# Sparse-attention and gated-MLP layer step for prompt and decode tokens

A Trainium2 kernel in Tile, and a series of changes to it. Each change is traced through the code, then its result is given.

The kernel runs one layer for 1,024 prompt tokens and 8 decode tokens: normalisation, projections, attention over compressed, selected and window keys, a gated spatial branch, a merge and the output projection. Work is written as Python generators given to `plan.add` with a rank; each emits instructions and yields until a tile or a condition is ready. Most large products split fp32 operands into a high and a low `float32r` part and accumulate in PSUM banks of the tags `mm`, `st`, `pv` and `mx`, while the vector, scalar and GpSimd engines do the elementwise work. The filler `stream(jobs)` walks a job list with streamed weight chunks and keeps intermediate tiles in the `th` slots of region `u`. Semaphores and slot waits follow from the tile accesses, so the order in which the generators emit instructions decides which value a read sees.

## The inputs

The reference program's inputs, by name, type and shape:

~~~text
x_prompt: float32 [1, 1024, 1024]
x_sample: float32 [8, 1, 1024]
cache_k_cmp: float32 [1, 80, 128, 2, 64]
cache_v_cmp: float32 [1, 80, 128, 2, 64]
cache_k_slc: float32 [1, 80, 128, 2, 64]
cache_v_slc: float32 [1, 80, 128, 2, 64]
cache_k_win: float32 [1, 8, 512, 2, 64]
cache_v_win: float32 [1, 8, 512, 2, 64]
page_table: int32 [8, 8]
c_prompt: float32 [1, 1024]
c_sample: float32 [8, 1024]
w_ada: float32 [1, 1024, 3072]
b_ada: float32 [1, 3072]
norm_g: float32 [1, 1024]
w_in: float32 [1, 1024, 5400]
q_norm_g: float32 [1, 64]
k_norm_g: float32 [1, 64]
cmp_pos_k: float32 [1, 32, 64]
cmp_pos_v: float32 [1, 32, 64]
w_cmp_k: float32 [1, 64, 64]
w_cmp_v: float32 [1, 64, 64]
vnorm_g: float32 [1, 512]
vnorm_b: float32 [1, 512]
w_s: float32 [1, 4, 128, 128]
b_s: float32 [1, 4, 128]
w_br_a: float32 [1, 512, 1024]
w_br_b: float32 [1, 512, 1024]
w_out: float32 [1, 1024, 1024]
~~~

## The kernel

This version passes the check below. Parts that the changes do not touch are left out, as marked.

~~~python
from contextlib import ExitStack
import numpy as np
import concourse.bass as bass
import concourse.tile as tile
from concourse import mybir
from concourse._compat import with_exitstack
F32 = mybir.dt.float32
FR = mybir.dt.float32r
BF = mybir.dt.bfloat16
I32 = mybir.dt.int32
AF = mybir.ActivationFunctionType
OP = mybir.AluOpType
AX = mybir.AxisListType
PSUM = bass.MemoryType.PSUM
T, D, S = 1024, 1024, 8
NT = T // 128
NK = D // 128
TT = T + S
PIECES = [(0, 344), (344, 344), (688, 344)]
NEG = -1e30
EPS = 1e-6
POS_S = 1024
class Pack:
    def __init__(self):
        self.cols, self.parts, self.n = {}, [], 0
    def put(self, name, x):
        x = np.asarray(x, np.float32)
        x = x.reshape(x.shape[0], -1)
        full = np.zeros((128, x.shape[1]), np.float32)
        full[:x.shape[0]] = x
        self.cols[name] = (self.n, self.n + x.shape[1])
        self.parts.append(full)
        self.n += x.shape[1]
    def array(self):
        return np.concatenate(self.parts, 1)
# ... lines 36 to 73 left out
class Plan:
    TICK, BUSY = 3413.0, 3060
    LATE = {"pe": 196.0, "dve": 127.0, "act": 170.0, "pool": 100.0}
    def __init__(self):
        self.free, self.bus, self.slots, self.rings, self.seen = {}, 0.0, {}, {}, {}
        self.columns, self.streams, self.last = {}, [], 0.0
    def tile(self, pool, uid, shape, dtype, name, bufs=1):
        t = pool.tile(shape, dtype, name=name, tag=name, bufs=bufs)
        n = self.rings.get((uid, name), 0)
        self.rings[uid, name] = n + 1
        self.slots[t.tensor.name] = (uid, name, n % bufs)
        return t
    def slot_free(self, uid, name, bufs):
        key = uid, name, self.rings.get((uid, name), 0) % bufs
        return max([x[2] + 60.0 for x in self.seen.get(key, ())] + [0.0])
    def box(self, ap):
        stride, n = ap.ap[0]
        p, lo = divmod(ap.offset, stride) if stride else (0, ap.offset)
        dims = [(abs(s), c) for s, c in ap.ap[1:] if c > 1]
        hi = lo + 1 + sum((c - 1) * s for s, c in dims)
        row = dims[0][0] if len(dims) > 1 else 0
        inner = hi - lo - (dims[0][1] - 1) * row if row else 0
        return self.slots.get(ap.tensor.name), (p, p + n, lo, hi, row if inner < row else 0, inner)
    @staticmethod
    def meet(x, y):
        if x[0] >= y[1] or y[0] >= x[1] or x[2] >= y[3] or y[2] >= x[3]:
            return False
        if x[4] and y[4] and x[4] != y[4] or not (x[4] or y[4]):
            return True
        row = x[4] or y[4]
        a, b = ((z[2] % row, z[2] % row + (z[5] if z[4] else z[3] - z[2])) for z in (x, y))
        return a[1] > row or b[1] > row or a[0] < b[1] and b[0] < a[1]
    def after(self, ap, writes_only, engine=None):
        slot, box = self.box(ap)
        t = 0.0
        for w, other, end, who in self.seen.get(slot, ()):
            if (w or not writes_only) and self.meet(box, other):
                if not who == engine == "pe":
                    t = max(t, end + (60.0 if engine in (None, "pe") else 0.0))
        return t
# ... lines 114 to 121 left out
    def cold(self, t):
        return self.columns.get(int(t // self.TICK) - 1, 0.0) < self.BUSY
# ... lines 124 to 182 left out
    def add(self, gen, rank, filler=False):
        self.streams.append([rank, gen, 0.0, None, filler])
# ... lines 185 to 204 left out
def nsa_gmlp_step(ctx: ExitStack, tc: tile.TileContext, a: dict):
# ... lines 206 to 209 left out
    class Region:
        def __init__(self, name, side):
            self.pool, self.name = tc.alloc_tile_pool(name=name, bufs=1, side=side), name
        def tile(self, shape, dtype, name, bufs=1):
            return plan.tile(self.pool, self.name, shape, dtype, name, bufs)
        def release(self):
            self.pool.release()
    def region(name, side):
        return Region(name, side)
    psum = ctx.enter_context(tc.tile_pool(name="psum", bufs=2, space=PSUM))
    ctx.enter_context(tc.manual_schedule())
    def bank(tag):
        return plan.tile(psum, "psum", [128, 512], F32, tag, 2)
    def bank_free(tag):
        return plan.slot_free("psum", tag, 2)
    turn = [0]
    def any_bank(tags):
        turn[0] += 1
        return bank(tags[turn[0] % len(tags)])
    def dma(out, in_):
        sp.dma_start(out, in_)
    def rows(name, n, m=128):
        return bass.AP(tensor=a[name].tensor, offset=a[name].offset, ap=[[0, m], [1, n]])
    def consts(pack, tile_, name, p=128):
        lo, hi = pack.cols[name]
        return tile_[:p, lo:hi]
    const = region("const", "left")
    main = const.tile([128, MAIN.n], F32, name="main")
    def K(name, p=128):
        return consts(MAIN, main, name, p)
    ident = K("ident")
    ident_bf = const.tile([128, 128], BF, name="ident_bf")
    ident4 = const.tile([128, 4, 128], BF, name="ident4")
    tri_bf = const.tile([128, 128], BF, name="tri_bf")
    far_bf = const.tile([128, 128], BF, name="far_bf")
    minus_half = const.tile([128, 16], F32, name="minus_half")
    gates = const.tile([128, NT + 1, 24], F32, name="gates")
    wck = const.tile([128, 2, 128], F32, name="wck")
    pem = const.tile([128, 2], F32, name="pem")
    poolT = const.tile([128, 2, 32], F32, name="poolT")
    hreg = region("h", "left")
    hh = hreg.tile([128, NK, TT], FR, name="hh")
    hl = hreg.tile([128, NK, TT], FR, name="hl")
    vreg = region("v", "left")
    v1 = vreg.tile([128, NT, 2, 2, 65], F32, name="v1")
    dram = ctx.enter_context(tc.tile_pool(name="dram", bufs=1, space=bass.MemoryType.DRAM))
    def spill(name, shape):
        return dram.tile(shape, F32, name=name)
# ... lines 258 to 260 left out
    def rsqrt(out, x, scale, n, p=128):
        dve.tensor_scalar(out, x, scale, EPS, op0=OP.mult, op1=OP.add)
        pool.tensor_tensor(out, out, minus_half[:p, :n], op=OP.pow)
    def split(hi, lo, x, engine=None):
        act.activation(hi, x, AF.Copy)
        (engine or dve).tensor_tensor(lo, x, hi.bitcast(F32), op=OP.subtract)
    nreg = region("n", "right")
    new = nreg.tile([S, 4, 128], F32, name="new")
    qs = nreg.tile([S, 4, 2, 64], F32, name="qs")
# ... lines 270 to 272 left out
    WBUFS = 10
    ready, ready_keys, used = {}, set(), [0]
    def weights(todo):
        raws, j = [], 0
        while j < len(todo):
            while len(raws) < min(j + (8 if todo[len(raws) - 1][0][0] == "ada" else 4), len(todo)):
                n = len(raws)
                at, tag, bufs = (p0, "araw", 4) if n % 2 and todo[n][0][0] == "ada" else (rawreg, "graw", 4)
                raws.append(at.tile([128, 512], F32, name=tag, bufs=bufs))
# ... lines 282 to 285 left out
            w = [tcw.tile([128, 512], FR, name=x, bufs=WBUFS) for x in ("gh", "gl")]
# ... lines 287 to 291 left out
    hx = p0.tile([128, NK, TT], F32, name="hx")
    def token_slice(i):
        return (slice(i * 128, i * 128 + 128), 128) if i < NT else (slice(T, TT), S)
    ORDER = [0, 1, 2, 3, NT, 4, 5, 6, 7]
    xts = {}
    def x_load(j):
        if j <= NT:
            i = ORDER[j]
            xts[i] = p0.tile([128, D], F32, name="xt", bufs=4)
            dma(xts[i][:token_slice(i)[1]], a["x"][token_slice(i)[0], :])
    def x_turned(first):
        x_load(first + 2)
        for j in range(first, NT + 1, 2):
# ... lines 305 to 308 left out
            ss = p0.tile([128, 2], F32, name="xss", bufs=4)
# ... lines 310 to 325 left out
    mod = p0.tile([128, 16, 10], F32, name="mod")
    mA = p0.tile([128, NK, 10], F32, name="mA")
    mB = mod[:, 0:8, :]
    hs = tcw.tile([128, NK, 40], FR, name="hs")
    cs = tcw.tile([128, NK, 42], FR, name="cs")
    bT = p0.tile([128, 24], F32, name="bT")
    ngT = p0.tile([128, NK], F32, name="ngT")
    turned = set()
    def turn_mod(q, b):
        yield b
        mrow = p0.tile([9, 512], F32, name="mrow")
# ... lines 337 to 349 left out
    def modulation():
# ... lines 351 to 369 left out
        for n in range(len(half) + 1):
            if n < len(half):
# ... lines 372 to 375 left out
                t[n] = p0.tile([128, 4, 128], F32, name="ht", bufs=2)[:, :, :m]
# ... lines 377 to 397 left out
    def ada_slices(qs_):
        return [(("ada", q, k), a["w_ada"][k, :, q * 512:q * 512 + 512], 512) for q in qs_ for k in range(NK)]
    pk = rawreg.tile([128, PACK1.n], F32, name="pk")
    pe2 = rawreg.tile([32, 2, 128], F32, name="pe2")
    cT = p0.tile([128, NK, 9], F32, name="cT")
# ... lines 403 to 408 left out
    def rope_tab(which):
        c = top.tile([128, NT + 1, 2, 64], F32, name="rt")
# ... lines 411 to 437 left out
    def fold(i, p, n):
        if i < NT:
            return p, 128
        t = tcw.tile([S, 512], F32, name="st0")
        act.activation(t[:, :n], p[32:40, :n], AF.Copy)
        dve.tensor_tensor(t[:, :n], t[:, :n], p[:S, :n], op=OP.add)
        return t, S
    def pool_rows(i, rows_, j):
        b = bank("mx")
        pe.matmul(b[:, 0:4], lhsT=rows_, rhs=consts(PACK1, pk, "pool4"), start=True, stop=True)
        dve.tensor_scalar(poolT[:, j, i * 4:i * 4 + 4], b[:, 0:4], pem[:, j:j + 1], None, op0=OP.add)
    def norm_rope(p, m, i, nh, t, final, done, x=None):
        if x is None:
            x = top.tile([128, 512], F32, name="nx", bufs=3)
        y = tcw.tile([128, 512], F32, name="ny", bufs=2)
        st = top.tile([128, 16], F32, name="nst", bufs=3)
# ... lines 454 to 472 left out
    def vg_post(i, p, done):
        p, m = fold(i, p, 408)
        vt = tcw.tile([128, 512], F32, name="ny", bufs=2)
# ... lines 476 to 493 left out
    def k_post(i, p, done):
        yield lambda: "k" in tabs
        p, m = fold(i, p, 384)
        kn = top.tile([128, 384], F32, name="kn", bufs=2) if i < NT else ks
# ... lines 498 to 511 left out
    def q_post(i, p, done):
        yield lambda: "q" in tabs
        p, m = fold(i, p, 512)
        x = top.tile([128, 512], F32, name="nx", bufs=3)
# ... lines 516 to 520 left out
    def gate_post(i, p, done):
        cols = slice(i * 512 - 2048, i * 512 - 1536)
        bg = top.tile([9, 512], F32, name="bg", bufs=2)
        dma(bg, bass.AP(tensor=a["b_gate"].tensor, offset=a["b_gate"].offset + cols.start, ap=[[0, 9], [1, 512]]))
        g = top.tile([9, 512], F32, name="gr", bufs=2)
# ... lines 526 to 531 left out
    def v_post(i, p, done):
        p, m = fold(i, p, 512)
        st = place["v"].tile([128, 16], F32, name="vst", bufs=2)
# ... lines 535 to 538 left out
        vn = place["v"].tile([128, 512], F32, name="vn", bufs=2)
# ... lines 540 to 546 left out
        t = tcw.tile([128, 512], F32, name="ny", bufs=2).rearrange("p (g t) -> p g t", g=4)[:, :, :n]
# ... lines 548 to 562 left out
    def after_proj(post, i, p, done):
        yield lambda: active[0] < 2
        active[0] += 1
        yield p
        yield from post(i, p, done)
        active[0] -= 1
# ... lines 569 to 579 left out
        def let_go(tag):
            live[tag] -= 1
# ... lines 582 to 633 left out
    class Chunk:
        def __init__(self, src, turn):
            self.src, self.n, self.own = src, src.shape[1], f"c{turn % 2}"
        def issue(self):
            self.raw = []
            for k in range(0, self.n, 4):
                r = late["u"].tile([128, 4, 128], F32, name="cr", bufs=2)
                dma(r, self.src[:, k:k + 4, :])
                self.raw.append(r)
        def split(self):
            self.hi = late["u"].tile([128, self.n, 128], FR, name=self.own + "h")
            self.lo = late["u"].tile([128, self.n, 128], FR, name=self.own + "l")
            for j, r in enumerate(self.raw):
                split(self.hi[:, 4 * j:4 * j + 4, :], self.lo[:, 4 * j:4 * j + 4, :], r)
    def ct_proj(hi, lo, xh, xl, pc, tags, got):
        t0, n = pc
        p = any_bank(tags)[:, :n]
        nk = hi.shape[1]
        j, last = 0, 3 * nk - 1
        for k in range(nk):
            for ww, x in ((hi, xh), (lo, xh), (hi, xl)):
                pe.matmul(p, lhsT=ww[:, k, :], rhs=x[:, k, t0:t0 + n], start=j == 0, stop=j == last)
                j += 1
                if j % 6 == 0:
                    if j > last:
                        got.append(p)
                    yield 0
    def stream(jobs):
        w = Chunk(jobs[0][0], 0)
        w.issue()
        yield w.raw[-1]
        w.split()
        for n, (_, body, when) in enumerate(jobs):
            if when is not None:
                yield when
            nxt = Chunk(jobs[n + 1][0], n + 1) if n + 1 < len(jobs) else None
            if nxt:
                nxt.issue()
            cut = nxt is None
            for j, t in enumerate(body(w)):
                if not cut and j >= 5 and plan.after(nxt.raw[-1], True) < plan.free["pe"]:
                    cut = True
# ... lines 676 to 679 left out
            w = nxt
            jobs_done[0] = n + 1
    def th_tile():
        return late["u"].tile([128, 344], F32, name="th", bufs=6)
    def gate_tanh(p, n):
        t = th_tile()[:, :n]
        act.activation(t, p, AF.Tanh, scale=0.5)
        return t
    def halves(h, l, x):
        act.activation(h, x, AF.Copy, scale=0.5)
        dve.scalar_tensor_tensor(l, x, 0.5, h.bitcast(F32), op0=OP.mult, op1=OP.subtract)
    FILL = ("mm",)
    ALL = ("mm", "st", "pv", "mx")
    mixed = []
    def u_body(g):
        def body(w):
            for pc in PIECES:
                sl = slice(pc[0], pc[0] + pc[1])
                got = []
                yield from ct_proj(w.hi, w.lo, hh, hl, pc, FILL, got)
                yield lambda: all(("v", i) in passed for i in range(pc[0] // 128, -(-sl.stop // 128)))
                t = th_tile()[:, :pc[1]]
                dve.tensor_tensor(t, xh[:, g, sl].bitcast(F32), xl[:, g, sl].bitcast(F32), op=OP.add)
                dve.tensor_tensor(t, t, got[0], op=OP.mult)
                mixed.append(t)
        return body
    def z_body(c, attn):
        def body(w):
            for pc in PIECES:
                sl = slice(pc[0], pc[0] + pc[1])
                got = []
                yield from ct_proj(w.hi, w.lo, hh, hl, pc, ALL if 1 in closed else FILL, got)
                t = gate_tanh(got[0], pc[1])
                dve.scalar_tensor_tensor(t, t, 1.0, got[0], op0=OP.add, op1=OP.mult)
                x = late["o"][:, c, sl] if attn else mixed.pop(0)
                dve.tensor_tensor(t, t, x, op=OP.mult)
                halves(xh[:, c, sl], xl[:, c, sl], t)
        return body
    m_d = [spill(f"m_d{c}", [128, TT]) for c in range(NK)]
    gated = []
    def gate_job(br, c):
        def body(w):
            if br == "a" and c == 0:
                open_merge()
            for pc in PIECES:
                got = []
                yield from ct_proj(w.hi, w.lo, hh, hl, pc, FILL if br == "b" else ALL, got)
                gated.append(gate_tanh(got[0], pc[1]))
        return body
    def merge_job(br, j):
        def body(w):
            for c in (2 * j, 2 * j + 1):
                for pc in PIECES:
                    sl = slice(pc[0], pc[0] + pc[1])
                    k4 = slice(c % 2 * 4, c % 2 * 4 + 4)
                    got = []
                    yield from ct_proj(w.hi[:, k4], w.lo[:, k4], xh, xl, pc, FILL if br == "b" else ALL, got)
                    t = gated.pop(0)
                    dve.scalar_tensor_tensor(t, t, 1.0, got[0], op0=OP.add, op1=OP.mult)
                    if br == "b":
                        dma(m_d[c][:, sl], t)
                    else:
                        pool.tensor_tensor(late["m"][:, c, sl], late["m"][:, c, sl], t, op=OP.add)
                if br == "a":
                    summed.append(c)
        return body
    summed = []
    jobs = []
    for g in range(4):
        jobs.append((a["w_u"][g], u_body(g), None))
        jobs.append((a["w_zb"][g], z_body(g, False), None))
    def merges(br):
        for j in range(4):
            for c in (2 * j, 2 * j + 1):
                jobs.append((a["w_g" + br][c], gate_job(br, c), None))
            jobs.append((a["w_br_" + br][j], merge_job(br, j), None))
    merges("b")
    jobs += [(a["w_za"][c], z_body(c, True), lambda c=c: c // 2 in closed) for c in range(4)]
    merges("a")
    def hand_over():
        yield lambda: all(("q", i) in passed for i in ORDER) and len(ready_keys) == len(slices)
        top.release()
        rawreg.release()
        late["u"] = region("u", "left")
        place["v"] = r = region("vx", "right")
        place["vgb"] = r.tile([128, 2, 512], F32, name="vgb")
        place["wsT"] = r.tile([128, 4, 128], F32, name="wsT")
        place["bsb"] = r.tile([128, 4, 128], F32, name="bsb")
        place["ws0"] = r.tile([128, 4], F32, name="ws0")
        dma(place["vgb"].rearrange("p a b -> p (a b)"), rows("vn_gb", 1024))
        dma(place["wsT"], a["wsT"])
        dma(place["bsb"].rearrange("p a b -> p (a b)"), rows("b_s", 512))
        dma(place["ws0"], rows("ws0", 4))
        for g in range(4):
            pool.affine_select(out=place["wsT"][:, g, :], in_=place["wsT"][:, g, :], pattern=[[1, 128]],
                               compare_op=OP.is_ge, fill=0.0, base=0, channel_multiplier=-1)
        plan.add(stream(jobs), 9, True)
    slices = ada_slices(range(4))
    for name, n, _ in P1:
# ... lines 779 to 787 left out
    plan.add(pem_rows(), 3)
    plan.go(until=lambda: len(h_ready) == NT + 1, slack=1500.0)
    p0.release()
    top = region("top", "right")
    rope = top.tile([128, NT + 1, 3, 32], F32, name="rope")
    gq = top.tile([128, 2, 64], F32, name="gq")
    ks = top.tile([S, 384], F32, name="ks")
    sreg = region("s", "left")
    xh = sreg.tile([128, 4, TT], FR, name="xh")
    xl = sreg.tile([128, 4, TT], FR, name="xl")
# ... lines 798 to 804 left out
    od = const.tile([128, 4, S], F32, name="od")
    def decode():
        pd = dreg.tile([128, PACKD.n], F32, name="pd")
        dma(pd, a["packd"])
        idx = dreg.tile([128, S], I32, name="idx")
        pg_i = dreg.tile([128, S], I32, name="pg_i")
        pg_f = dreg.tile([128, S], F32, name="pg_f")
        dma(pg_i, a["pages"])
        def KD(name, p=128):
            return consts(PACKD, pd, name, p)
        dve.tensor_copy(pg_f, pg_i)
        dve.tensor_scalar(idx, pg_f, 16.0, KD("jmod"), op0=OP.mult, op1=OP.add)
        def gather(name, s):
            t = dreg.tile([128, 8, 128], F32, name="gk", bufs=4)
            pool.indirect_dma_start(out=t.rearrange("p t c -> p (t c)"), out_offset=None, in_=a[name],
                                    in_offset=bass.IndirectOffsetOnAxis(ap=idx[:, s:s + 1], axis=0))
            return t
        def window(src, dst, newrow, s):
            t = dreg.tile([128, 512], F32, name="gw", bufs=2)
# ... lines 824 to 835 left out
        order = {"gk": [(f"cache_k_{x}", s) for s in range(S) for x in ("cmp", "slc")]
                 + [(f"cache_v_{x}", s) for x in ("cmp", "slc") for s in range(S)],
                 "gw": [(x, s) for x in ("w_k", "w_v") for s in range(S)]}
        def fetch(kind):
            while order[kind] and room[kind]:
                room[kind] -= 1
                what, s = order[kind].pop(0)
                if what == "w_k":
                    ahead[what, s] = window(a["cache_k_win"], a["s_k_win"], new[:, 1, :], s)
                elif what == "w_v":
                    ahead[what, s] = window(a["cache_v_win"], a["s_v_win"], new[:, 3, :], s)
                else:
                    ahead[what, s] = gather(what, s)
        def drop(kind, n=1):
            room[kind] += n
            fetch(kind)
        fetch("gk")
        fetch("gw")
        qpad = dreg.tile([128, 1088], FR, name="qpad")
        qall = dreg.tile([128, 64], F32, name="qall")
# ... lines 856 to 865 left out
        knT = dreg.tile([128, S], F32, name="knT")
# ... lines 867 to 870 left out
        def qp(s):
            return qpad[:, s * 128:s * 128 + 128]
        gsel = dreg.tile([64, 8, 3], F32, name="gsel")
        dg = dreg.tile([64, 32], F32, name="dg")
# ... lines 875 to 880 left out
        plT = dreg.tile([128, 2, S, 32], F32, name="plT")
        st2 = [bank("st"), bank("st")]
        def pooled(name, s):
            t = ahead.pop((name, s))
            yield t
            red = dreg.tile([128, 128], F32, name="red", bufs=2)
            dve.tensor_reduce(red, t.rearrange("p t c -> p c t"), op=OP.add, axis=AX.X)
            drop("gk")
            reds.append(red)
        def pooled_out(s, b):
            pe.matmul(b[:, s, :], lhsT=reds.pop(0), rhs=KD("pool32"), start=True, stop=True)
        reds = []
        def turn4(t, j0):
# ... lines 894 to 896 left out
            kh = dreg.tile([128, 512], FR, name="kh", bufs=2)
            kl = dreg.tile([128, 512], FR, name="kl", bufs=2)
# ... lines 899 to 902 left out
        def scores(dst, s, k):
            for x in k:
                pe.matmul(dst, lhsT=qp(s), rhs=x, start=s == 0 and x is k[0], stop=s == S - 1 and x is k[1])
        pb = bank("pv")[:, :256].rearrange("p (s c) -> p s c", s=S)
        prev = None
        for s in range(S):
            yield from pooled("cache_k_cmp", s)
            t = ahead.pop(("cache_k_slc", s))
            yield t
            k0 = turn4(t, 0)
            if prev is not None:
                scores(*prev)
            yield None
# ... lines 916 to 926 left out
        kch = dreg.tile([128, 512], FR, name="kh", bufs=2)
        kcl = dreg.tile([128, 512], FR, name="kl", bufs=2)
# ... lines 929 to 932 left out
        for s in range(S):
            for x in (kch, kcl):
                pe.matmul(b[:, :32], lhsT=qp(s), rhs=x[:, s * 32:s * 32 + 32], start=s == 0 and x is kch,
                          stop=s == S - 1 and x is kcl)
        def fold2(out, b):
            act.activation(out, b[64:128], AF.Copy)
            dve.tensor_tensor(out, out, b[0:64], op=OP.add)
        def softmax(x, mcol, gcol):
            yield None
            dve.tensor_reduce(dg[:, mcol:mcol + 1], x, op=OP.max, axis=AX.X)
            yield None
            dve.tensor_scalar(dg[:, mcol:mcol + 1], dg[:, mcol:mcol + 1], -0.125, None, op0=OP.mult)
            act.activation(x, x, AF.Exp, bias=dg[:, mcol:mcol + 1], scale=0.125, accum_out=dg[:, mcol + 1:mcol + 2])
            yield None
            dve.reciprocal(dg[:, mcol + 1:mcol + 2], dg[:, mcol + 1:mcol + 2])
            if gcol is not None:
                dve.tensor_tensor(dg[:, mcol + 1:mcol + 2], dg[:, mcol + 1:mcol + 2], dg[:, gcol:gcol + 1],
                                  op=OP.mult)
            yield None
            dve.tensor_scalar(x, x, dg[:, mcol + 1:mcol + 2], None, op0=OP.mult)
            yield None
        pc = dreg.tile([64, 32], F32, name="pc")
        fold2(pc, b[:, :32])
        yield from softmax(pc, 4, None)
        pb = bank("pv")[:, :256].rearrange("p (s c) -> p s c", s=S)
        yield from pooled("cache_v_cmp", 0)
        yield None
        b = bank("mx")
        pe.matmul(b[:64, :32], lhsT=KD("gmat", 64), rhs=pc, start=True, stop=True)
        imp = dreg.tile([64, 80], F32, name="imp")
        dve.memset(imp[:, 0:17], 0.0)
# ... lines 964 to 969 left out
        pcx = dreg.tile([64, S, 32], F32, name="pcx")
        dve.tensor_scalar(pc, pc, dg[:, 0:1], None, op0=OP.mult)
        dve.tensor_tensor(pcx, pc[:, None, :].to_broadcast([64, S, 32]),
                          KD("d01", 64)[:, :, None].to_broadcast([64, S, 32]), op=OP.mult)
        yield None
        sc = dreg.tile([64, 1032], F32, name="sc")
        for hf in range(2):
            x = sc[:, hf * 512:hf * 512 + 512]
            yield None
            fold2(x, st2[hf])
            yield None
            x4 = x.rearrange("p (t b x) -> p t b x", t=4, x=8)
            dve.tensor_tensor(x4, x4, sel[:, None, :, None].to_broadcast([64, 4, 16, 8]), op=OP.add)
        b = bank("mx")
        pe.matmul(b[:64, :S], lhsT=qall, rhs=knT, start=True, stop=True)
        dve.tensor_tensor(sc[:, 1024:1032], b[:64, :S], KD("dmask", 64), op=OP.add)
        yield from softmax(sc, 6, 1)
        sw = bank("st")
        prev = None
        for s in range(S):
            if s:
                yield from pooled("cache_v_cmp", s)
            t = ahead.pop(("w_k", s))
            yield t
            k = turn4(t, 0)
            pooled_out(s, pb)
            drop("gw")
            if prev is not None:
                scores(*prev)
            prev = (sw, s, k)
            yield None
        dve.tensor_scalar(plT[:, 1], pb, pem[:, 1:2], None, op0=OP.add)
        scores(*prev)
        pw = dreg.tile([64, 512], F32, name="pw")
        fold2(pw, sw)
        yield from softmax(pw, 8, 2)
        def turn_p(x, n, name):
            b = bank("mx")[:, :n * 64].rearrange("p (t c) -> p t c", t=n)
            for j in range(n):
                pe.transpose(b[:, j, :], x[:, j * 128:j * 128 + 128], ident[:64, :64])
            t = dreg.tile([128, n, 128], FR, name=name)
            act.activation(t[:, :, 0:64], b, AF.Copy)
            dve.tensor_tensor(t[:, :, 64:128], b, t[:, :, 0:64].bitcast(F32), op=OP.subtract)
            return t
        psT = turn_p(sc, 8, "psT")
        b = bank("mx")
        pe.transpose(b[:S, :64], sc[:, 1024:1032], ident[:64, :64])
        pnT = dreg.tile([S, 64], F32, name="pnT")
        dve.tensor_copy(pnT, b[:S, :64])
# ... lines 1019 to 1025 left out
        pcT = dreg.tile([128, 2, 64], F32, name="pcT")
        dve.tensor_copy(pcT, b[:, :128].rearrange("p (a c) -> p a c", a=2))
        vcd = dreg.tile([128, 2, 128], F32, name="vcd")
        act.activation(vcd, b[:, 128:384].rearrange("p (a c) -> p a c", a=2), AF.Copy)
        yield None
        pwT = turn_p(pw, 4, "pwT")
        oc = dreg.tile([64, 128], F32, name="oc")
        b = bank("mx")
# ... lines 1034 to 1040 left out
        def values(dst, p, j0, vh, vl, start):
            for n in range(2):
                for v in (vh, vl):
                    pe.matmul(dst, lhsT=p[:, j0 + n, :], rhs=v[:, n, :], start=start and n == 0 and v is vh, stop=False,
                              skip_group_check=True)
        for s in range(0, S, 2):
            dst = acc[s // 4][:, (s % 4) * 128:(s % 4) * 128 + 256]
            two = [[ahead.pop((w, s + x)) for x in range(2)] for w in ("cache_v_slc", "w_v")]
            for t in two[0]:
                yield t
            for j in range(0, 12, 2):
# ... lines 1052 to 1054 left out
                vh = dreg.tile([128, 2, 256], FR, name="kh", bufs=2)
                vl = dreg.tile([128, 2, 256], FR, name="kl", bufs=2)
                src, j0, p = (two[0], j, psT) if j < 8 else (two[1], j - 8, pwT)
                for x in range(2):
                    xs = slice(x * 128, x * 128 + 128)
                    split(vh[:, :, xs], vl[:, :, xs], src[x][:, j0:j0 + 2])
                if j in (6, 10):
                    drop("gk" if j == 6 else "gw", 2)
                if pend:
                    values(*pend.pop())
                pend.append((dst, p, j0, vh, vl, s % 4 == 0 and j == 0))
                yield None
        values(*pend.pop())
        over.add("values")
        yield None
        tmp = dreg.tile([64, 512], F32, name="pw")
        tm2 = dreg.tile([64, 128], F32, name="tm2")
        for hf in range(2):
            yield None
            fold2(tmp, acc[hf])
            yield None
            t4 = tmp.rearrange("p (s c) -> p s c", s=4)
            dve.tensor_tensor(t4, t4, KD("d01", 64)[:, 4 * hf:4 * hf + 4, None].to_broadcast([64, 4, 128]), op=OP.mult)
            yield None
            dve.tensor_reduce(tm2, tmp.rearrange("p (s c) -> p c s", s=4), op=OP.add, axis=AX.X)
            dve.tensor_tensor(oc, oc, tm2, op=OP.add)
        dve.tensor_scalar(tm2[:, 0:64], oc[:, 0:64], KD("mg", 64)[:, 0:1], None, op0=OP.mult)
# ... lines 1082 to 1094 left out
    za = zreg.tile([128, 4, TT], F32, name="za")
    late["o"] = za
    areg = region("a", "right")
    L1 = areg.tile([128, 2, T], FR, name="L1")
    L2 = areg.tile([96, 2, T], FR, name="L2")
    BT = [areg.tile([128, 4, 32], F32, name=f"BT{n}") for n in range(2)]
    kc1 = areg.tile([128, 2, 64], FR, name="kc1")
    vc4 = areg.tile([128, 2, 4, 64], F32, name="vc4")
    def q_load(j):
        if j < 2 * NT:
            q4s[j] = areg.tile([128, 256], F32, name="q4", bufs=3)
            dma(q4s[j], q_d[j % NT][:, j // NT * 256:j // NT * 256 + 256])
    def k_load(n):
        if n < 8:
            g, w, hf = n // 4, n // 2 % 2, n % 2
            k4s[n] = areg.tile([128, 4, 64], F32, name="k4", bufs=2)
            dma(k4s[n], k_d[hf].rearrange("(t p) c -> p t c", p=128)[:, :, w * 128 + g * 64:w * 128 + g * 64 + 64])
    q4s, k4s = {}, {}
    def prepare():
        for n in range(2):
            k_load(n)
        for j in range(3):
            q_load(j)
        dve.tensor_copy(za[:, :, T:TT], od)
        for t in BT:
            pool.memset(t, 0.0)
        pool.memset(vc4, 0.0)
        pool.memset(kc1.bitcast(F32), 0.0)
        ers = []
        for w in range(2):
            ers.append(areg.tile([96, 512], F32, name="pt", bufs=2))
            dma(ers[w][64:96, :], a["erows"][:, 0, w * 512:w * 512 + 512])
        b = bank("mx")
        pe.matmul(b[:, 0:32], lhsT=wck[:, 0, :], rhs=poolT[:, 0, :], start=True, stop=True)
        pe.matmul(b[:32, 128:256], lhsT=poolT[:, 1, :], rhs=wck[:, 1, :], start=True, stop=True)
        for g in range(2):
            gs = slice(g * 64, g * 64 + 64)
            for hf in range(2):
                dve.tensor_copy(kc1[hf * 64:hf * 64 + 64, g, 0:32], b[gs, 0:32])
            dve.tensor_tensor(kc1[0:64, g, 32:64], b[gs, 0:32], kc1[gs, g, 0:32].bitcast(F32), op=OP.subtract)
            for r in range(4):
                act.activation(vc4[32 * r:32 * r + 32, g, r, :], b[:32, 128 + g * 64:192 + g * 64], AF.Copy)
        plan.add(keys(), 0)
        for w in range(2):
            for hf in range(2):
                er = ers.pop(0)
                yield er[64:96]
                dve.tensor_copy(L2[64:96, w, hf * 512:hf * 512 + 512], er[64:96, :])
                if w == 0:
                    ers.append(areg.tile([96, 512], F32, name="pt", bufs=2))
                    dma(ers[-1][64:96, :], a["erows"][:, 1, hf * 512:hf * 512 + 512])
        yield None
    built, part = set(), set()
    def keys():
        for g in range(2):
            for w in range(2):
                if g:
                    yield lambda: (0, NT - 1, w) in part
                for hf in range(2):
                    k4 = k4s.pop(4 * g + 2 * w + hf)
                    yield k4
                    yield lambda: cuts[0] < 2
                    cuts[0] += 1
                    s4 = areg.tile([128, 4, 2, 64], FR, name="s4", bufs=2)
                    act.activation(s4[:, :, 0, :], k4, AF.Copy)
                    dve.tensor_tensor(s4[:, :, 1, :], k4, s4[:, :, 0, :].bitcast(F32), op=OP.subtract)
                    k_load(4 * g + 2 * w + hf + 2)
                    yield None
                    b = bank("mx").rearrange("p (t k) -> p t k", t=4)
                    for t in range(4):
                        pe.transpose(b[:, t, :], s4[:, t].rearrange("p a d -> p (a d)").bitcast(F32), ident)
                    cuts[0] -= 1
                    b = b.rearrange("p t k -> p (t k)")
                    ts = slice(hf * 512, hf * 512 + 512)
                    act.activation(L1[0:64, w, ts], b[0:64], AF.Copy)
                    dve.tensor_copy(L1[64:128, w, ts], L1[0:64, w, ts])
                    act.activation(L2[0:64, w, ts], b[64:128], AF.Copy)
                    yield 0
                built.add((g, w))
    got, tiles, cuts = {}, [0, 0], [0]
    def spans(i):
        return [(0, k) for k in range(i + 1)] + [(1, k) for k in range(max(0, i - 4), i + 1)]
    def front(g, i):
        nb = 2 * (i + 1)
        q4 = q4s.pop(g * NT + i)
        yield q4
        q4 = q4.rearrange("p (r d) -> p r d", r=4)
        yield lambda: cuts[0] < 2
        cuts[0] += 1
        s4 = areg.tile([128, 4, 2, 64], FR, name="s4", bufs=2)
# ... lines 1185 to 1192 left out
        R = areg.tile([128, 4, 128], FR, name="R", bufs=3)
        R2 = areg.tile([96, 4, 128], FR, name="R2", bufs=3)
# ... lines 1195 to 1200 left out
        e = areg.tile([128, 4, 32], F32, name="ce", bufs=2)
        st = areg.tile([128, 32], F32, name="cst", bufs=3)
# ... lines 1203 to 1209 left out
        bm = areg.tile([128, 64], F32, name="bm", bufs=2)
        wm = areg.tile([128, 24], F32, name="wm", bufs=2)
# ... lines 1212 to 1231 left out
        def one():
            w, c = todo.pop(0)
            if (g, w) not in built:
                yield lambda: (g, w) in built
            yield bank_free("mx")
            maxima(w, flat[w], c, 128 if w else 64, wm if w else bm)
# ... lines 1238 to 1245 left out
        pg = areg.tile([128, 128], F32, name="pg", bufs=2)
# ... lines 1247 to 1251 left out
        if i >= 4:
            imp = areg.tile([128, 64], F32, name="imp", bufs=2)
# ... lines 1254 to 1264 left out
        pgT = areg.tile([128, 128], F32, name="pgT", bufs=3)
# ... lines 1266 to 1271 left out
        B = BT[i % 2]
# ... lines 1273 to 1291 left out
    def back(g, i, f, o):
# ... lines 1293 to 1296 left out
        def scores(n):
            w, k = todo[n]
            s = bank("st")
            sl = slice(k * 128, k * 128 + 128)
            mask = tri_bf if k == i else far_bf if w and k == i - 4 else None
            pe.matmul(s, lhsT=L1[:, w, sl], rhs=Rf, start=True, stop=False)
            pe.matmul(s, lhsT=L2[:, w, sl], rhs=R2f, start=False, stop=mask is None)
            if mask is not None:
                pe.matmul(s, lhsT=mask, rhs=ident4.rearrange("p r q -> p (r q)"), start=False, stop=True)
            pts[n] = areg.tile([128, 512], F32, name="pt", bufs=2)
            act.activation(pts[n], s, AF.Exp, scale=0.125)
        scores(0)
        scores(1)
        for n, (w, k) in enumerate(todo):
            yield pts[n]
            if n == 0 or todo[n - 1][0] != w:
                pv[w] = bank("pv")[:, :260].rearrange("p (r d) -> p r d", r=4)
            pt = pts.pop(n)
            for r in range(4):
                pe.matmul(pv[w][:, r, :], lhsT=pt[:, r * 128:r * 128 + 128], rhs=v1[:, k, w, g, :],
                          start=r == 0 and (n == 0 or todo[n - 1][0] != w), stop=False, skip_group_check=True)
            if n + 1 == len(todo) or todo[n + 1][0] != w:
                yield lambda: tiles[1] == 8 * g + i
# ... lines 1320 to 1322 left out
                ow = areg.tile([128, 4, 64], F32, name=f"o{w}")
                dve.tensor_tensor(ow, pv[w][:, :, 0:64], x[:, :, None].to_broadcast([128, 4, 64]), op=OP.mult)
                o.append(ow)
                part.add((g, i, w))
            if n + 2 < len(todo):
                scores(n + 2)
    def close(g, i, pgT, o):
        b = bank("mx")
        pe.matmul(b[:, :256], lhsT=pgT, rhs=vc4[:, g].rearrange("p r d -> p (r d)"), start=True, stop=True)
        oc = areg.tile([128, 256], F32, name="oc")
        act.activation(oc, b[:, :256], AF.Copy)
        o0, o1 = (x.rearrange("p r d -> p (r d)") for x in o)
        pool.tensor_tensor(o0, o0, o1, op=OP.add)
        pool.tensor_tensor(o0, o0, oc, op=OP.add)
        yield None
        b = bank("mx")[:, :256].rearrange("p (c q) -> p c q", c=2)
# ... lines 1339 to 1343 left out
            closed.add(g)
    def fronts():
        yield from prepare()
        for j in range(2 * NT):
            yield lambda: tiles[0] + 2 >= j and tiles[1] + 2 >= j and len(got) + tiles[0] + 2 > j
            plan.add(front(j // NT, j % NT), 1)
    def backs():
        for g in range(2):
            for i in range(NT):
                yield lambda: (g, i) in got
                o = []
                yield from back(g, i, got[g, i], o)
                tiles[0] += 1
                plan.add(close(g, i, got.pop((g, i))[2], o), 0)
    plan.add(fronts(), 1)
    plan.add(backs(), 2)
    plan.go(until=lambda: 1 in closed)
    areg.release()
    def open_merge():
        zreg.release()
        mreg = late["mr"] = region("m", "right")
        late["m"] = m = mreg.tile([128, NK, TT], F32, name="m")
        late["gate_b"] = mreg.tile([128, D], F32, name="gate_b")
        late["gate_s"] = mreg.tile([S, D], F32, name="gate_s")
        late["ms"] = mreg.tile([128, NK, 40], FR, name="ms")
        for c in range(NK):
            dma(m[:, c, :], m_d[c])
        dma(late["gate_s"], gate_d[0:S])
        dma(late["gate_b"], bass.AP(tensor=gate_d.tensor, offset=gate_d.offset + S * D, ap=[[0, 128], [1, D]]))
        dve.memset(late["ms"].bitcast(F32), 0.0)
        late["o1"] = region("o1", "right")
        plan.add(out_weights(), 1)
        plan.add(m_halves(), 0)
        plan.add(out(), 2)
    def m_halves():
        for k in range(NK):
            yield lambda: k in summed and jobs_done[0] >= len(jobs) - 1
            halves(hh[:, k, :], hl[:, k, :], late["m"][:, k, :])
            dve.tensor_copy(late["ms"][:, k, 0:8], hh[:, k, T:TT])
            dve.tensor_copy(late["ms"][:, k, 32:40], hl[:, k, T:TT])
            yield None
    OUT = [(q, k) for q in range(2) for k in range(NK)]
    FIRST = 5
    ws, xts, tile_of = {}, {}, {}
    def out_weights():
        raws = []
        for n in range(len(OUT) + 1):
            if n < len(OUT):
                q, k = OUT[n]
                raws.append(late["o1"].tile([128, 512], F32, name="oraw", bufs=2))
                dma(raws[n], a["w_out"][:, k, q * 512:q * 512 + 512])
            if n >= 1:
                if n > FIRST:
                    yield lambda: "o2" in late
                yield raws[n - 1]
                reg, bufs = (late["o1"], FIRST) if n <= FIRST else (late["o2"], len(OUT) - FIRST)
                w = [reg.tile([128, 512], FR, name=x, bufs=bufs) for x in ("oh", "ol")]
                split(w[0], w[1], raws[n - 1])
                ws[OUT[n - 1]] = w
    TURNS = [(i, q) for q in range(2) for i in ([0, 1, 2, 3, NT, 4, 5, 6, 7])]
    def x_in(j):
        if j < len(TURNS):
            i, q = TURNS[j]
            xts[i, q] = late["o2"].tile([128, 512], F32, name="xr", bufs=3)
            dma(xts[i, q][:token_slice(i)[1]], a["x"][token_slice(i)[0], q * 512:q * 512 + 512])
    def out():
        yield lambda: jobs_done[0] == len(jobs)
        late["u"].release()
        sreg.release()
        vreg.release()
        late["o2"] = region("o2", "left")
        for j in range(3):
            x_in(j)
        for j, (i, q) in enumerate(TURNS):
            sl, n = token_slice(i)
            p = any_bank(ALL)
            for k in range(NK):
                yield lambda: (q, k) in ws
                w = ws[q, k]
                yield w[1]
                if i < NT:
                    for x, ww in ((hh, w[0]), (hh, w[1]), (hl, w[0])):
                        pe.matmul(p, lhsT=x[:, k, sl], rhs=ww, start=k == 0 and x is hh and ww is w[0],
                                  stop=k == NK - 1 and x is hl)
                else:
                    for ww in w:
                        pe.matmul(p[:40], lhsT=late["ms"][:, k, :], rhs=ww, start=k == 0 and ww is w[0],
                                  stop=k == NK - 1 and ww is w[1])
                yield 0
            plan.add(y_out(j, p), 0)
    def y_out(j, p):
# ... lines 1435 to 1437 left out
        y = late["o2"].tile([128, 512], F32, name="y", bufs=3)
# ... lines 1439 to 1455 left out
def _layout(i):
# ... lines 1457 to 1468 left out
    w = f["w_in"][0].reshape(NK, 128, 5400)
    def cols(lo, hi):
        return w[:, :, lo:hi].transpose(1, 0, 2)
    def chunks(lo, hi):
        return w[:, :, lo:hi].reshape(NK, 128, -1, 128).transpose(2, 1, 0, 3)
    a["w_q"], a["w_k"], a["w_vg"], a["w_v"] = cols(0, 512), cols(512, 896), cols(896, 1304), cols(2328, 2840)
# ... lines 1475 to 1493 left out
_OUTS = [("y_prompt", (T, D), (1, T, D)), ("y_sample", (S, D), (S, 1, D))]
# ... lines 1495 to 1499 left out
def kernel(**inputs):
# ... lines 1501 to 1504 left out
    for name, arr in _layout(inputs).items():
        arrays[f"in_{name}_dram"] = arr
        aps[name] = nc.dram_tensor(f"in_{name}_dram", arr.shape, mybir.dt.from_np(arr.dtype),
                                   kind="ExternalInput").ap()
    for i, (name, shape, _) in enumerate(_OUTS):
        aps[name] = nc.dram_tensor(f"out_{i}_dram", shape, F32, kind="ExternalOutput").ap()
# ... lines 1511 to 1515 left out
~~~

## The check

Each version is built for the chip and then run in the instruction-level simulator with its race detector on. The run must end, and the outputs must be finite and agree with the reference within bounds. A version can fail by a data race (a PSUM bank conflict among them), a semaphore race, a deadlock, NaN or inf, wrong values, a read of memory that it has not written, or a refusal by the build. The simulator fills memory that was never written with NaN and refuses most reads of bytes that still belong to an earlier tile. Tile gives a tile its slot at its first write; tiles of one tag take their slots in the order in which the code first writes them, while other ready work may be reordered; a deadlock over slots is found when the kernel is built.

## Change 1, to the kernel above

~~~diff
--- before.py
+++ after.py
@@ -938,22 +938,17 @@
             act.activation(out, b[64:128], AF.Copy)
             dve.tensor_tensor(out, out, b[0:64], op=OP.add)
         def softmax(x, mcol, gcol):
-            yield None
             dve.tensor_reduce(dg[:, mcol:mcol + 1], x, op=OP.max, axis=AX.X)
-            yield None
             dve.tensor_scalar(dg[:, mcol:mcol + 1], dg[:, mcol:mcol + 1], -0.125, None, op0=OP.mult)
             act.activation(x, x, AF.Exp, bias=dg[:, mcol:mcol + 1], scale=0.125, accum_out=dg[:, mcol + 1:mcol + 2])
-            yield None
             dve.reciprocal(dg[:, mcol + 1:mcol + 2], dg[:, mcol + 1:mcol + 2])
             if gcol is not None:
                 dve.tensor_tensor(dg[:, mcol + 1:mcol + 2], dg[:, mcol + 1:mcol + 2], dg[:, gcol:gcol + 1],
                                   op=OP.mult)
-            yield None
             dve.tensor_scalar(x, x, dg[:, mcol + 1:mcol + 2], None, op0=OP.mult)
-            yield None
         pc = dreg.tile([64, 32], F32, name="pc")
         fold2(pc, b[:, :32])
-        yield from softmax(pc, 4, None)
+        softmax(pc, 4, None)
         pb = bank("pv")[:, :256].rearrange("p (s c) -> p s c", s=S)
         yield from pooled("cache_v_cmp", 0)
         yield None
@@ -975,15 +970,13 @@
         sc = dreg.tile([64, 1032], F32, name="sc")
         for hf in range(2):
             x = sc[:, hf * 512:hf * 512 + 512]
-            yield None
             fold2(x, st2[hf])
-            yield None
             x4 = x.rearrange("p (t b x) -> p t b x", t=4, x=8)
             dve.tensor_tensor(x4, x4, sel[:, None, :, None].to_broadcast([64, 4, 16, 8]), op=OP.add)
         b = bank("mx")
         pe.matmul(b[:64, :S], lhsT=qall, rhs=knT, start=True, stop=True)
         dve.tensor_tensor(sc[:, 1024:1032], b[:64, :S], KD("dmask", 64), op=OP.add)
-        yield from softmax(sc, 6, 1)
+        softmax(sc, 6, 1)
         sw = bank("st")
         prev = None
         for s in range(S):
@@ -1002,7 +995,7 @@
         scores(*prev)
         pw = dreg.tile([64, 512], F32, name="pw")
         fold2(pw, sw)
-        yield from softmax(pw, 8, 2)
+        softmax(pw, 8, 2)
         def turn_p(x, n, name):
             b = bank("mx")[:, :n * 64].rearrange("p (t c) -> p t c", t=n)
             for j in range(n):
@@ -1120,10 +1113,11 @@
             pool.memset(t, 0.0)
         pool.memset(vc4, 0.0)
         pool.memset(kc1.bitcast(F32), 0.0)
-        ers = []
         for w in range(2):
-            ers.append(areg.tile([96, 512], F32, name="pt", bufs=2))
-            dma(ers[w][64:96, :], a["erows"][:, 0, w * 512:w * 512 + 512])
+            for hf in range(2):
+                er = areg.tile([96, 512], F32, name="pt", bufs=2)
+                dma(er[64:96, :], a["erows"][:, w, hf * 512:hf * 512 + 512])
+                dve.tensor_copy(L2[64:96, w, hf * 512:hf * 512 + 512], er[64:96, :])
         b = bank("mx")
         pe.matmul(b[:, 0:32], lhsT=wck[:, 0, :], rhs=poolT[:, 0, :], start=True, stop=True)
         pe.matmul(b[:32, 128:256], lhsT=poolT[:, 1, :], rhs=wck[:, 1, :], start=True, stop=True)
@@ -1134,15 +1128,6 @@
             dve.tensor_tensor(kc1[0:64, g, 32:64], b[gs, 0:32], kc1[gs, g, 0:32].bitcast(F32), op=OP.subtract)
             for r in range(4):
                 act.activation(vc4[32 * r:32 * r + 32, g, r, :], b[:32, 128 + g * 64:192 + g * 64], AF.Copy)
-        plan.add(keys(), 0)
-        for w in range(2):
-            for hf in range(2):
-                er = ers.pop(0)
-                yield er[64:96]
-                dve.tensor_copy(L2[64:96, w, hf * 512:hf * 512 + 512], er[64:96, :])
-                if w == 0:
-                    ers.append(areg.tile([96, 512], F32, name="pt", bufs=2))
-                    dma(ers[-1][64:96, :], a["erows"][:, 1, hf * 512:hf * 512 + 512])
         yield None
     built, part = set(), set()
     def keys():
@@ -1344,6 +1329,7 @@
             closed.add(g)
     def fronts():
         yield from prepare()
+        plan.add(keys(), 0)
         for j in range(2 * NT):
             yield lambda: tiles[0] + 2 >= j and tiles[1] + 2 >= j and len(got) + tiles[0] + 2 > j
             plan.add(front(j // NT, j % NT), 1)
~~~

The change makes `softmax` a plain function without yields, drops two yields around `fold2`, has `prepare` load and copy each `erows` piece in turn, and adds `keys` only after `prepare`. Two things are to be checked: whether the four `er` tiles can pass through the two `pt` slots with each piece reaching its place in `L2`, and whether `dg` and `sc` keep every dependency without the yields.

Each pass of the new loop in `prepare` takes one tile of the two `pt` slots, fills it with `dma(er[64:96, :], a["erows"][:, w, hf * 512:hf * 512 + 512])` and reads it with one `dve.tensor_copy` into `L2[64:96, w, hf * 512:hf * 512 + 512]`. The third tile takes its slot when the first is released. The first tile's only reader is copy one, which stands earlier in the code and needs DMA one but no later `pt` tile. Four tiles therefore pass through two slots without a circle, and source and destination carry the same `w` and `hf`. `fronts` adds `keys` and every `front` after this.

`softmax` now holds no `yield`, so each plain call runs its body at once. DVE writes `dg` column `mcol`, ACT reads it as bias and writes column `mcol + 1`, and DVE inverts that and scales `x`. These are accesses to tracked tiles, so each order gets a semaphore wait where it needs one. The pairs 4-5, 6-7 and 8-9 are disjoint. `sc` receives 512 + 512 + 8 = 1,032 columns before `softmax(sc, 6, 1)`. Every dependency stands.

Verdict: it passes the check.

Result: the version passed the check.

## Change 2, on top of change 1

~~~diff
--- before.py
+++ after.py
@@ -945,10 +945,12 @@
             if gcol is not None:
                 dve.tensor_tensor(dg[:, mcol + 1:mcol + 2], dg[:, mcol + 1:mcol + 2], dg[:, gcol:gcol + 1],
                                   op=OP.mult)
+            yield None
             dve.tensor_scalar(x, x, dg[:, mcol + 1:mcol + 2], None, op0=OP.mult)
+            yield None
         pc = dreg.tile([64, 32], F32, name="pc")
         fold2(pc, b[:, :32])
-        softmax(pc, 4, None)
+        yield from softmax(pc, 4, None)
         pb = bank("pv")[:, :256].rearrange("p (s c) -> p s c", s=S)
         yield from pooled("cache_v_cmp", 0)
         yield None
@@ -970,7 +972,9 @@
         sc = dreg.tile([64, 1032], F32, name="sc")
         for hf in range(2):
             x = sc[:, hf * 512:hf * 512 + 512]
+            yield None
             fold2(x, st2[hf])
+            yield None
             x4 = x.rearrange("p (t b x) -> p t b x", t=4, x=8)
             dve.tensor_tensor(x4, x4, sel[:, None, :, None].to_broadcast([64, 4, 16, 8]), op=OP.add)
         b = bank("mx")
@@ -1063,12 +1067,9 @@
         tmp = dreg.tile([64, 512], F32, name="pw")
         tm2 = dreg.tile([64, 128], F32, name="tm2")
         for hf in range(2):
-            yield None
             fold2(tmp, acc[hf])
-            yield None
             t4 = tmp.rearrange("p (s c) -> p s c", s=4)
             dve.tensor_tensor(t4, t4, KD("d01", 64)[:, 4 * hf:4 * hf + 4, None].to_broadcast([64, 4, 128]), op=OP.mult)
-            yield None
             dve.tensor_reduce(tm2, tmp.rearrange("p (s c) -> p c s", s=4), op=OP.add, axis=AX.X)
             dve.tensor_tensor(oc, oc, tm2, op=OP.add)
         dve.tensor_scalar(tm2[:, 0:64], oc[:, 0:64], KD("mg", 64)[:, 0:1], None, op0=OP.mult)
~~~

The change puts two yields back into `softmax`, calls it with `yield from` for `pc`, restores two yields around `fold2(x, st2[hf])`, and removes three yields from the closing loop over `acc`. Two things are to be checked: whether `acc[hf]` is complete when `fold2` reads it into `tmp`, and whether the body of `softmax` runs at each of its three call sites.

The value loop runs `s` over 4 pairs and `j` over 6 steps. Each pass appends one entry to `pend` and emits the entry before it; the `values(*pend.pop())` after the loop emits the last. All 24 calls, 4 matmuls each and 48 per `acc` bank, stand before `fold2(tmp, acc[hf])`. Its reads depend on those writes through the bank, with or without the removed yields, so `acc[hf]` is complete.

`softmax` now contains two `yield None` lines, which makes it a generator function: a call only builds a generator object. `yield from softmax(pc, 4, None)` drives that object to its end. The other two sites still read `softmax(sc, 6, 1)` and `softmax(pw, 8, 2)`; their objects are dropped and no instruction of the body is emitted.

So `sc` keeps its raw scores plus the additive terms `sel` and `dmask`, and `pw` keeps raw window scores: no maximum, `AF.Exp`, reciprocal or gate. `turn_p` transposes both into `psT` and `pwT`, `values` multiplies V by them, and the decode tokens' output `y_sample` is wrong.

Verdict: it gives wrong values.

Result: the version gave wrong values.

~~~text
output 0 (1, 1024, 1024): relative error 1.302e-06 (under 2e-2 is asked for); farthest at (0, 913, 130): 159.9596710205078 for 159.95924377441406
output 1 (8, 1, 1024): relative error 6.621e+30 (under 2e-2 is asked for); farthest at (4, 0, 578): 1.0848027557493986e+33 for -21.920330047607422
output 2 (1, 1, 1024, 2, 64): relative error 5.323e-07 (under 2e-2 is asked for); farthest at (0, 0, 789, 1, 14): 0.28899088501930237 for 0.28899410367012024
output 3 (1, 1, 1024, 2, 64): relative error 5.741e-07 (under 2e-2 is asked for); farthest at (0, 0, 572, 0, 10): -11.905061721801758 for -11.905046463012695
output 4 (1, 1, 1024, 2, 64): relative error 5.334e-07 (under 2e-2 is asked for); farthest at (0, 0, 102, 1, 33): -1.3720828294754028 for -1.3720861673355103
[cut]
~~~

## Change 3, on top of change 1

~~~diff
--- before.py
+++ after.py
@@ -1063,12 +1063,9 @@
         tmp = dreg.tile([64, 512], F32, name="pw")
         tm2 = dreg.tile([64, 128], F32, name="tm2")
         for hf in range(2):
-            yield None
             fold2(tmp, acc[hf])
-            yield None
             t4 = tmp.rearrange("p (s c) -> p s c", s=4)
             dve.tensor_tensor(t4, t4, KD("d01", 64)[:, 4 * hf:4 * hf + 4, None].to_broadcast([64, 4, 128]), op=OP.mult)
-            yield None
             dve.tensor_reduce(tm2, tmp.rearrange("p (s c) -> p c s", s=4), op=OP.add, axis=AX.X)
             dve.tensor_tensor(oc, oc, tm2, op=OP.add)
         dve.tensor_scalar(tm2[:, 0:64], oc[:, 0:64], KD("mg", 64)[:, 0:1], None, op0=OP.mult)
~~~

The change removes the three yields from the loop at the end of `decode` that folds `acc[hf]` into `tmp`, masks it, reduces it into `tm2` and adds it to `oc`. Two things are to be checked: whether every `values` matmul into `acc[hf]` is ordered before `fold2` reads it, and whether the second pass overwrites `tmp` and `tm2` only after the first pass has read them.

`values` emits 4 matmuls per call, and the loop over 4 values of `s` and 6 of `j` leads to 24 calls, the last of them after it. The destination is `acc[s // 4]`, so each bank receives 48 matmuls. The last call is `values(*pend.pop())`, which stands before `over.add("values")` and before the loop. The Trainium skill's PSUM page says that matmuls complete in program order. `fold2(tmp, acc[hf])` reads the bank through ACT for `b[64:128]` and through DVE for `b[0:64]`, and both reads depend on those writes. The bank is complete when it is read.

In the first pass ACT writes `tmp`, DVE adds to it, masks it through `t4`, and `dve.tensor_reduce(tm2, ...)` is its last reader. The second pass begins with the ACT write of `tmp`; this write-after-read crosses engines and gets a semaphore wait on that reduce. `tm2` is read by `dve.tensor_tensor(oc, oc, tm2, op=OP.add)` before the second reduce, later in the code on DVE, writes it. Both halves reach `oc` with their own data; the yields carried none of these orders.

Verdict: it passes the check.

Result: the version passed the check.

## Change 4, on top of change 1

~~~diff
--- before.py
+++ after.py
@@ -680,7 +680,7 @@
             w = nxt
             jobs_done[0] = n + 1
     def th_tile():
-        return late["u"].tile([128, 344], F32, name="th", bufs=6)
+        return late["u"].tile([128, 344], F32, name="th", bufs=4)
     def gate_tanh(p, n):
         t = th_tile()[:, :n]
         act.activation(t, p, AF.Tanh, scale=0.5)
@@ -697,7 +697,8 @@
                 sl = slice(pc[0], pc[0] + pc[1])
                 got = []
                 yield from ct_proj(w.hi, w.lo, hh, hl, pc, FILL, got)
-                yield lambda: all(("v", i) in passed for i in range(pc[0] // 128, -(-sl.stop // 128)))
+                yield lambda: all(("v", ORDER[-1]) in passed and ("v", i) in passed
+                                  for i in range(pc[0] // 128, -(-sl.stop // 128)))
                 t = th_tile()[:, :pc[1]]
                 dve.tensor_tensor(t, xh[:, g, sl].bitcast(F32), xl[:, g, sl].bitcast(F32), op=OP.add)
                 dve.tensor_tensor(t, t, got[0], op=OP.mult)
@@ -715,47 +716,53 @@
                 dve.tensor_tensor(t, t, x, op=OP.mult)
                 halves(xh[:, c, sl], xl[:, c, sl], t)
         return body
+    t_d = {(br, c): spill(f"t_d{br}{c}", [128, TT]) for br in "ab" for c in range(NK)}
     m_d = [spill(f"m_d{c}", [128, TT]) for c in range(NK)]
-    gated = []
     def gate_job(br, c):
         def body(w):
-            if br == "a" and c == 0:
-                open_merge()
             for pc in PIECES:
                 got = []
-                yield from ct_proj(w.hi, w.lo, hh, hl, pc, FILL if br == "b" else ALL, got)
-                gated.append(gate_tanh(got[0], pc[1]))
+                yield from ct_proj(w.hi, w.lo, hh, hl, pc, FILL, got)
+                dma(t_d[br, c][:, pc[0]:pc[0] + pc[1]], gate_tanh(got[0], pc[1]))
         return body
     def merge_job(br, j):
         def body(w):
-            for c in (2 * j, 2 * j + 1):
-                for pc in PIECES:
-                    sl = slice(pc[0], pc[0] + pc[1])
-                    k4 = slice(c % 2 * 4, c % 2 * 4 + 4)
-                    got = []
-                    yield from ct_proj(w.hi[:, k4], w.lo[:, k4], xh, xl, pc, FILL if br == "b" else ALL, got)
-                    t = gated.pop(0)
-                    dve.scalar_tensor_tensor(t, t, 1.0, got[0], op0=OP.add, op1=OP.mult)
-                    if br == "b":
-                        dma(m_d[c][:, sl], t)
-                    else:
-                        pool.tensor_tensor(late["m"][:, c, sl], late["m"][:, c, sl], t, op=OP.add)
-                if br == "a":
-                    summed.append(c)
+            if br == "a" and j == 0:
+                open_merge()
+            todo = [(2 * j + x, pc) for x in range(2) for pc in PIECES]
+            ts = []
+            def fetch():
+                if len(ts) < len(todo):
+                    c, (t0, n) = todo[len(ts)]
+                    ts.append(th_tile()[:, :n])
+                    dma(ts[-1], t_d[br, c][:, t0:t0 + n])
+            fetch()
+            fetch()
+            for n, (c, pc) in enumerate(todo):
+                sl = slice(pc[0], pc[0] + pc[1])
+                k4 = slice(c % 2 * 4, c % 2 * 4 + 4)
+                got = []
+                yield from ct_proj(w.hi[:, k4], w.lo[:, k4], xh, xl, pc, FILL if br == "b" else ALL, got)
+                t = ts[n]
+                dve.scalar_tensor_tensor(t, t, 1.0, got[0], op0=OP.add, op1=OP.mult)
+                if br == "b":
+                    dma(m_d[c][:, sl], t)
+                else:
+                    pool.tensor_tensor(late["m"][:, c, sl], late["m"][:, c, sl], t, op=OP.add)
+                    if pc is PIECES[-1]:
+                        summed.append(c)
+                fetch()
         return body
     summed = []
     jobs = []
     for g in range(4):
         jobs.append((a["w_u"][g], u_body(g), None))
         jobs.append((a["w_zb"][g], z_body(g, False), None))
-    def merges(br):
-        for j in range(4):
-            for c in (2 * j, 2 * j + 1):
-                jobs.append((a["w_g" + br][c], gate_job(br, c), None))
-            jobs.append((a["w_br_" + br][j], merge_job(br, j), None))
-    merges("b")
+    jobs += [(a["w_gb"][c], gate_job("b", c), None) for c in range(NK)]
+    jobs += [(a["w_br_b"][j], merge_job("b", j), None) for j in range(4)]
+    jobs += [(a["w_ga"][c], gate_job("a", c), None) for c in range(NK)]
     jobs += [(a["w_za"][c], z_body(c, True), lambda c=c: c // 2 in closed) for c in range(4)]
-    merges("a")
+    jobs += [(a["w_br_a"][j], merge_job("a", j), None) for j in range(4)]
     def hand_over():
         yield lambda: all(("q", i) in passed for i in ORDER) and len(ready_keys) == len(slices)
         top.release()
@@ -1363,7 +1370,7 @@
         plan.add(out(), 2)
     def m_halves():
         for k in range(NK):
-            yield lambda: k in summed and jobs_done[0] >= len(jobs) - 1
+            yield lambda: k in summed
             halves(hh[:, k, :], hl[:, k, :], late["m"][:, k, :])
             dve.tensor_copy(late["ms"][:, k, 0:8], hh[:, k, T:TT])
             dve.tensor_copy(late["ms"][:, k, 32:40], hl[:, k, T:TT])
~~~

The change cuts the `th` ring to four, passes gate results through `t_d` in DRAM, reorders the jobs, moves `open_merge` to the first branch-a `merge_job`, and lets `m_halves` wait on `summed` alone. Two things are to be checked: whether all stream reads of `hh` and `hl` precede their overwriting by `m_halves`, and whether four `th` slots cover the tiles live in `mixed` and `ts`.

The list holds 36 jobs: 8 of `u_body` and `z_body`, 8 gates b, 4 merges b, 8 gates a, 4 `z_body(c, True)`, 4 merges a. Merges pass `xh, xl` to `ct_proj`, so job 32 is the last stream reader of `hh` and `hl`. `summed.append(c)` stands in merges a, jobs 33 to 36. Every such read is thus emitted before `halves(hh[:, k, :], ...)`, whose writes wait for it. `open_merge` also follows the last read of `late["o"]` before it releases `zreg`.

`u_body` leaves 3 `th` tiles in `mixed`, and `z_body` adds 1, which makes four. The piece's own instructions are the last readers of its tile and of the popped one, so slots return. A gate's tile is read at once by the `dma` into `t_d`. A merge fetches 2 and then one after the last reader of each of the first four pieces: two unread and one being consumed, three of four slots. Six fetches match six entries of `todo`, and each follows the gate's write of `t_d`. The ring suffices.

Verdict: it passes the check.

Result: the version passed the check.

## Change 5, on top of change 3

~~~diff
--- before.py
+++ after.py
@@ -1360,7 +1360,7 @@
         plan.add(out(), 2)
     def m_halves():
         for k in range(NK):
-            yield lambda: k in summed and jobs_done[0] >= len(jobs) - 1
+            yield lambda: k in summed
             halves(hh[:, k, :], hl[:, k, :], late["m"][:, k, :])
             dve.tensor_copy(late["ms"][:, k, 0:8], hh[:, k, T:TT])
             dve.tensor_copy(late["ms"][:, k, 32:40], hl[:, k, T:TT])
~~~

The change shortens the wait in `m_halves`, so that each `k` is processed once it is in `summed`, without the condition on `jobs_done`. Two things are to be checked: whether `late["m"][:, k, :]` holds its full sum when `halves` reads it, and whether no job still to be emitted reads the `hh[:, k, :]` and `hl[:, k, :]` that `halves` overwrites.

`open_merge` loads `late["m"][:, c, :]` from `m_d[c]`, and `merge_job("a", j)` adds three pieces with `pool.tensor_tensor(late["m"][:, c, sl], ...)` before `summed.append(c)`. `halves` is emitted after that and depends on those writes. Its input is the full sum.

`merges("a")` interleaves its jobs: gates 0 and 1, merge 0, gates 2 and 3, merge 1, up to merge 3. Each gate job calls `ct_proj(w.hi, w.lo, hh, hl, pc, ...)`, which for every piece reads all 8 chunks `x[:, k, t0:t0 + n]`. Merge 0 puts 0 and 1 into `summed` while the six gate jobs for `c` from 2 to 7 are still to be emitted.

`yield lambda: k in summed` is then true, and `m_halves`, of rank 0 beside the stream's rank 9, emits `halves(hh[:, 0, :], hl[:, 0, :], ...)`. Later gate matmuls come after this write in the code, so their dependency makes them read half the merged sum instead of the normalised input. No race arises; the remaining tanh gates are wrong, and both `y_prompt` and `y_sample` inherit the error.

Verdict: it gives wrong values.

Result: the version gave wrong values.

~~~text
output 0 (1, 1024, 1024): relative error 7.423e-02 (under 2e-2 is asked for); farthest at (0, 274, 988): 36.526676177978516 for 57.70815658569336
output 1 (8, 1, 1024): relative error 1.455e-01 (under 2e-2 is asked for); farthest at (2, 0, 608): 37.619449615478516 for 61.99040985107422
output 2 (1, 1, 1024, 2, 64): relative error 5.323e-07 (under 2e-2 is asked for); farthest at (0, 0, 789, 1, 14): 0.28899088501930237 for 0.28899410367012024
output 3 (1, 1, 1024, 2, 64): relative error 5.741e-07 (under 2e-2 is asked for); farthest at (0, 0, 572, 0, 10): -11.905061721801758 for -11.905046463012695
output 4 (1, 1, 1024, 2, 64): relative error 5.334e-07 (under 2e-2 is asked for); farthest at (0, 0, 102, 1, 33): -1.3720828294754028 for -1.3720861673355103
[cut]
~~~

## Change 6, to the kernel above

~~~diff
--- before.py
+++ after.py
@@ -680,7 +680,7 @@
             w = nxt
             jobs_done[0] = n + 1
     def th_tile():
-        return late["u"].tile([128, 344], F32, name="th", bufs=6)
+        return late["u"].tile([128, 344], F32, name="th", bufs=4)
     def gate_tanh(p, n):
         t = th_tile()[:, :n]
         act.activation(t, p, AF.Tanh, scale=0.5)
~~~

The change lowers the number of slots of the `th` tag in `th_tile` from six to four and leaves all users of the tiles as they were. Two things are to be checked: whether `z_body` can obtain its `th` tiles while `mixed` holds those of `u_body`, and whether the `th` tiles that `gated` holds before `merge_job` consumes them fit in the slots.

`u_body` leaves 3 `th` tiles in `mixed`, one per piece. `z_body` takes one more in `gate_tanh`, four in all, and its own `tensor_tensor` and `halves` are the last readers of that tile and of the popped one. Two slots return before the next piece needs one, so these jobs fit.

`merges("b")` runs `gate_job` for `c` 0 and 1 before `merge_job` 0: 2 × 3 = 6 tiles go into `gated`, and `gated.pop(0)` comes only in the merge. Gate tiles 1 to 4 hold all four slots. The tanh of piece 5 waits for a fifth slot, and piece 6 comes after it in the order of first writes.

Pieces 5 and 6 each sit in a bank of `FILL`, which is `mm` alone with two slots, and neither bank is released until its tanh has read it. The merge's first product needs an `mm` bank after both. Tile 1 is released only after the merge's `scalar_tensor_tensor` with that product and the `dma` to `m_d`. Tanh 5 waits for tile 1, tile 1 for the product, the product for tanh 5's bank: the circle is closed.

Verdict: it deadlocks.

Result: the version deadlocked.

~~~text
DeadlockException: Deadlock detected!
Tile gk_4056 (needed by I-4059, InstDMACopy from kernel.py::171) is waiting for a slot of tag 'gk' (without tag= or offset=, a tile's tag is its name) of pool 'd' (bufs=4); all of that tag's slots are held by gk_3789, gk_3820, gk_3875, gk_3955.
Tile th_3977 (needed by I-3978, InstActivation from kernel.py::171) is waiting for a slot of tag 'th' (without tag= or offset=, a tile's tag is its name) of pool 'u' (bufs=4); all of that tag's slots are held by th_3809, th_3864, th_3897, th_3944.
Tile cr_4028 (needed by I-4029, InstDMACopy from kernel.py::171) is waiting for a slot of tag 'cr' (without tag= or offset=, a tile's tag is its name) of pool 'u' (bufs=2); all of that tag's slots are held by cr_3899, cr_3901.
[cut]
~~~

## Change 7, on top of change 3

~~~diff
--- before.py
+++ after.py
@@ -1110,11 +1110,10 @@
             pool.memset(t, 0.0)
         pool.memset(vc4, 0.0)
         pool.memset(kc1.bitcast(F32), 0.0)
+        ers = []
         for w in range(2):
-            for hf in range(2):
-                er = areg.tile([96, 512], F32, name="pt", bufs=2)
-                dma(er[64:96, :], a["erows"][:, w, hf * 512:hf * 512 + 512])
-                dve.tensor_copy(L2[64:96, w, hf * 512:hf * 512 + 512], er[64:96, :])
+            ers.append(areg.tile([96, 512], F32, name="pt", bufs=2))
+            dma(ers[w][64:96, :], a["erows"][:, 0, w * 512:w * 512 + 512])
         b = bank("mx")
         pe.matmul(b[:, 0:32], lhsT=wck[:, 0, :], rhs=poolT[:, 0, :], start=True, stop=True)
         pe.matmul(b[:32, 128:256], lhsT=poolT[:, 1, :], rhs=wck[:, 1, :], start=True, stop=True)
~~~

The change replaces the loop in `prepare` that loads four `erows` pieces and copies each into `L2` by one that loads two pieces into `pt` tiles kept in `ers`. Two things are to be checked: whether `L2[64:96]` is fully written for both values of `w` before `back` multiplies with it, and whether the `pt` slots taken by `ers` become free for `pts`.

`L2` has 96 rows. `keys` fills rows 0 to 63 with `act.activation(L2[0:64, w, ts], b[64:128], AF.Copy)`. Rows 64 to 95 were written by `dve.tensor_copy(L2[64:96, w, hf * 512:hf * 512 + 512], er[64:96, :])`, which the diff deletes. `prepare` now loads two pieces into `ers` and does nothing more with them, and its memsets cover `BT`, `vc4` and `kc1`. The `erows` half for `w` equal to 1 is not loaded either.

`back` issues `pe.matmul(s, lhsT=L2[:, w, sl], rhs=R2f, ...)`, which reads all 96 rows, 32 of them without a write for either `w`. `areg` lies on the right side, where `hand_over` had put region `vx` with `wsT`; the unwritten bytes still belong to such an earlier tile, and the simulator refuses the read. A chip would multiply the stale bytes into the scores.

The two `pt` tiles in `ers` have their DMA as their only access, so both slots are released when it ends and `pts` can take them. The slots hold; the read of `L2` does not.

Verdict: it reads memory that it has not written, or goes out of bounds.

Result: the version read memory that it had not written, or went out of bounds.

~~~text
RuntimeError: Attempt to read data for sbuf tensor L2_4803 (id: 712) accessed memory that's potentially conflicting with
  - wsT_2188 (line 81, id: 397)
~~~
